# A change to a kernel

A Trainium2 kernel in raw Bass. Each change is traced through the code before it is run; then its result is given, and at the end why.

## The inputs

From the reference program:

~~~python
D_MODEL = 1024
BATCH = 1
SEQ = 1024
DEPTH = 1
HG_HEADS = 4
HG_DK = 128
HG_DV = 128
HG_WIDTH = HG_HEADS * HG_DK
HG_CHUNK = 64
DA_HEADS = 4
DA_HEAD = 64
DA_VDIM = 2 * DA_HEAD
DA_QK_WIDTH = DA_HEADS * 2 * DA_HEAD
DA_WIDTH = DA_HEADS * DA_VDIM
Q_BLOCK = 128
ROPE_THETA = 10000.0
N_GROUPS = 4
EXPERTS_PER_GROUP = 8
N_EXPERTS = N_GROUPS * EXPERTS_PER_GROUP
TOP_K = 2
D_FF_EXPERT = 512
MOE_BLOCK = 128
EPS = 1e-6
IN_COLS = 4 * HG_WIDTH + 2 * DA_QK_WIDTH + DA_WIDTH + 2 * D_MODEL
HEAD_DIM = 64
MIX_WIDTH = D_MODEL
A_HEADS = (MIX_WIDTH // 2) // HEAD_DIM
A_KV_HEADS = 2
A_GROUP = A_HEADS // A_KV_HEADS
B_HEADS = (MIX_WIDTH // 2) // HEAD_DIM
WINDOW = 128
BLOCK = 128
D_FF = 4 * D_MODEL
A_Q_W = A_HEADS * HEAD_DIM
A_KV_W = A_KV_HEADS * HEAD_DIM
B_W = B_HEADS * HEAD_DIM
IN_SPLITS = tuple(np.cumsum([A_Q_W, A_KV_W, A_KV_W, B_W, B_W, B_W]).tolist())
IN_WIDTH = A_Q_W + 2 * A_KV_W + 3 * B_W + B_HEADS
_drawn_inputs = setup_inputs
def setup_inputs(seed=0):
    out = dict(first_inputs(seed))
    for name, value in second_inputs(seed + 1).items():
        if name != "x":
            out[name + "_2"] = value
    return out
def setup_inputs(seed=0):
    import zlib
    import numpy as np
    out = dict(_drawn_inputs(seed))
    spreads = {}
    factors = {'hg_out_norm': 3.116,
     'b_router_group': 3.491,
     'attn_norm_g_2': 5.658,
     'q_norm_a_2': 8.0,
     'k_norm_a_2': 8.0,
     'sink_logits_2': 193.978,
     'q_norm_b_2': 8.0,
     'k_norm_b_2': 8.0,
     'mlp_norm_g_2': 3.506}
    for name, (base, spread) in spreads.items():
        noise = np.random.default_rng([zlib.crc32(name.encode()), seed]).standard_normal(out[name].shape)
        drawn = base * np.exp(spread * noise) if base else spread * noise
        out[name] = __import__('jax').numpy.asarray(drawn.astype(out[name].dtype))
    for name, factor in factors.items():
        out[name] = (out[name] * factor).astype(out[name].dtype)
    return out
~~~

## The kernel

This version passes the check below. Parts that the changes do not touch are left out, as marked.

~~~python
from contextlib import ExitStack
import math
import numpy as np
import concourse.bass as bass
import concourse.mybir as mybir
from concourse.alu_op_type import AluOpType as ALU
ACT = mybir.ActivationFunctionType
AX = mybir.AxisListType
F32, F32R, BF16, I32 = mybir.dt.float32, mybir.dt.float32r, mybir.dt.bfloat16, mybir.dt.int32
P = 128
S, D = 1024, 1024
NT, ND = S // P, D // P
N = 512
EPS = 1e-6
KB = 1024
HG_H, HG_D, CHUNK = 4, 128, 64
NCH = S // CHUNK
DA_H, DA_D = 4, 64
# ... lines 19 to 26 left out
HD, AH, AKV, BH = 64, 8, 2, 8
BAUG = HD + 4 + 2 * NT
# ... lines 29 to 49 left out
    def at(self, name, kb, shape, dt=F32):
        self.n += 1
        return self.nc.alloc_sbuf_tensor_at(f"{name}_{self.n}", list(shape), dt, offset=self.base + (int(kb * KB) + 31) // 32 * 32)
RINGS, CONST, ACTS, FREE, XRES = 0, 24, 32, 96, 175
class Env:
    def __init__(self, nc, ctx, dram):
        self.nc, self.ctx, self.d, self.nsem = nc, ctx, dram, 0
        base = (nc.sbuf_base + 31) // 32 * 32
        ctx.enter_context(nc.sbuf_tensor("arena", [P, 207 * KB // 4], F32))
        self.mem = Mem(nc, base)
        self.pair = [ctx.enter_context(nc.psum_tensor(f"banks{i}", [P, 2 * N], F32)) for i in range(4)]
        self.bank = [self.pair[i // 2][:, i % 2 * N:i % 2 * N + N] for i in range(8)]
        at = self.mem.at
# ... lines 63 to 68 left out
        self.ident = at("ident", CONST, [P, P])
# ... lines 70 to 74 left out
    def sem(self, name):
        self.nsem += 1
        self.sems.append(self.nc.alloc_semaphore(name=f"{name}_{self.nsem}"))
        return self.sems[-1]
# ... lines 79 to 86 left out
def norm_rows(v, gain, load_from=None, experts=False):
    nc, at, sem, d = v.nc, v.mem.at, v.sem, v.d
# ... lines 89 to 100 left out
    rows_in = [sem(f"rows_in{t}") for t in range(NT)] if experts or load_from is not None else None
# ... lines 102 to 114 left out
    def sync(sp, first_weights):
        if experts:
            rows_of = d["y"].rearrange("(k t p) c -> t p k c", p=P, t=NT)
        def load_rows(t):
            if load_from is not None:
                sp.dma_start(v.xres[:, t, :], load_from[t * P:(t + 1) * P, :]).then_inc(rows_in[t], 16)
            if experts:
                if t >= SLOTS:
                    sp.wait_ge(added, t - SLOTS + 1)
                sp.dma_start(y[:, t % SLOTS, :, :], rows_of[t, :, 0:TOPK, :]).then_inc(rows_in[t], 16)
# ... lines 125 to 144 left out
    def scalar(act, first_weights):
        def weigh_first(tiles):
            for t in tiles:
                act.wait_ge(rows_in[t], 16)
# ... lines 149 to 152 left out
        for g, tiles in enumerate(groups):
            if experts and g + 1 < HALF_GROUPS:
                weigh_first(groups[g + 1])
            for t in tiles:
                if experts:
                    act.wait_ge(added, t + 1)
                elif load_from is not None:
                    act.wait_ge(rows_in[t], 16)
# ... lines 161 to 169 left out
    def vector(dve):
        _, then = chain(dve, link)
        def add_experts(tiles):
            for t in tiles:
                dve.wait_ge(rows_in[t], 16)
# ... lines 175 to 180 left out
        def evacuate_lo(t):
            for h in range(2):
                n = 2 * t + h
                dve.wait_ge(hi_done, n + 1)
                dve.tensor_tensor(lo_of(h, t), tr_bank(n), hi_of(h, t).bitcast(F32), ALU.subtract).then_inc(lo_done, 1)
# ... lines 186 to 210 left out
    def turn(pe, t):
        pe.wait_ge(xs_done, t + 1)
        for h in range(2):
# ... lines 214 to 216 left out
            for c in range(4):
                k = 4 * h + c
                last = pe.transpose(tr_banks(n)[:, c * P:(c + 1) * P], xs[:, t % XS, k * P:(k + 1) * P], v.ident[:, :])
# ... lines 220 to 231 left out
        self.after = None
        self.units = NT if kind == "nat" else 2 * (cols // P)
def dense_stage(v, tiles, dve_program, act_steps=None, act_after=None, sp_before=None, sp_steps=None, sems=None, prelude=None):
    nc, sem = v.nc, v.sem
# ... lines 236 to 242 left out
    with nc.Block() as block:
# ... lines 244 to 298 left out
        def _(pool):
            def low(pool, i):
                cols = turns[i][0].cols
                pool.wait_ge(hi_done, i + 1)
                pool.tensor_tensor(v.w_lo[:, i % RING, :cols], v.w_raw[:, i % RING, :cols],
                                   v.w_hi[:, i % RING, :cols].bitcast(F32), ALU.subtract).then_inc(lo_done, 1)
# ... lines 305 to 361 left out
class Heads:
    def __init__(self, v, name, dst, heads, at_kb):
        at, sem = v.mem.at, v.sem
        self.dst, self.h = dst, heads
        self.sq = at(name + "_sq", at_kb, [P, heads * HD])
        self.ss = at(name + "_ss", at_kb + 2, [P, NT, heads])
        self.rt = at(name + "_rt", at_kb + 2.25, [P, NT, heads])
        self.r = at(name + "_r", at_kb + 2.5, [P, NT, heads])
        self.tmp = at(name + "_tmp", at_kb + 2.75, [P, NT, heads])
        self.ms_done, self.rt_done = sem(name + "_ms"), sem(name + "_rt")
    def take(self, dve, then, bank, t, free):
        x = self.dst(t)
        src = bank.rearrange("p (h d) -> p h d", h=self.h)
        dve.tensor_copy(x, src).then_inc(free, 1)
# ... lines 376 to 392 left out
def rotate(dve, done, then, x, cos, sin, tmp, turned):
    half = HD // 2
# ... lines 395 to 403 left out
    done(dve.tensor_tensor(x1, t[0], t[1], ALU.subtract))
    dve.tensor_tensor(x2, t[2], t[3], ALU.add).then_inc(turned, 1)
HG_W, DA_W = HG_H * HG_D, DA_H * 2 * DA_D
COL = dict(zip(("hq", "hf", "hi", "hog", "dq", "dk", "dv", "gate_hg", "gate_da"),
               np.cumsum([0] + [HG_W] * 4 + [DA_W] * 3 + [D]).tolist()))
def block1_tensors(v):
    at = v.mem.at
    v.hqT = at("hqT", FREE, [P, HG_H, S])
    v.hfT = at("hfT", FREE + 16, [P, HG_H, S])
    v.hv = at("hv", FREE + 32, [P, NT, HG_W])
# ... lines 414 to 421 stand in the diff
    def __init__(self, v):
        at, sem = v.mem.at, v.sem
        self.v = v
# ... lines 425 to 441 left out
        same = [m for m in range(n) if self.bank_of(m) == self.bank_of(n) and (m < 2 * HG_BLOCKS) == (n < 2 * HG_BLOCKS)]
# ... lines 443 to 453 left out
    def low(self, pool, b):
        pool.wait_ge(self.hi_done, b + 1)
        pool.tensor_tensor(self.lo[b % 2][:, :, :], self.raw_of(b), self.hi[b % 2][:, :, :].bitcast(F32), ALU.subtract).then_inc(self.lo_done, 1)
# ... lines 457 to 481 left out
        b, half = divmod(n, 2)
        sp.wait_ge(self.read, n + 1)
        sp.dma_start(self.v.d["gateT"][b // ND, b % ND, :, half * N:half * N + N], self.staged[:, n % 2, :]).then_inc(self.stored[n % 2], 16)
def project1_stage(v):
    nc, at, sem, d = v.nc, v.mem.at, v.sem, v.d
    act_ops = (v.act_hi, v.act_lo)
    w_in = d["w_in"]
    order = ["dq", "dv", "dk", "hf", "hog", "hq", "hi"]
# ... lines 490 to 494 left out
    q_heads = Heads(v, "dq", lambda t: v.dq[:, t, :].rearrange("p (h d) -> p h d", d=DA_D), 8, temps)
    k_heads = Heads(v, "dk", lambda t: v.dk[:, t, :].rearrange("p (h d) -> p h d", d=DA_D), 8, temps + 3)
# ... lines 497 to 499 left out
    cos, sin = at("cos", 29, [P, NT, DA_D // 2]), at("sin", 30, [P, NT, DA_D // 2])
    gains = at("gains", 28, [P, 2, DA_D])
# ... lines 502 to 506 left out
    def load_tables(sp):
        sp.dma_start(cos[:, :, :], d["rope_cos"].rearrange("(t p) c -> p t c", p=P)).then_inc(tables, 16)
        sp.dma_start(sin[:, :, :], d["rope_sin"].rearrange("(t p) c -> p t c", p=P)).then_inc(tables, 16)
        sp.dma_start(gains[:, 0, :], d["da_q_norm"].broadcast_to([P, DA_D])).then_inc(tables, 16)
        sp.dma_start(gains[:, 1, :], d["da_k_norm"].broadcast_to([P, DA_D])).then_inc(tables, 16)
# ... lines 512 to 531 left out
    def keep_queries(act):
        act.wait_ge(turned_in, NT)
        act.dma_start(rows_of(d["dq"]), v.dq[:, :, :]).then_inc(kept, 16)
    def keep_keys(act):
        act.wait_ge(turned_in, 2 * NT)
        act.dma_start(rows_of(d["dk"]), v.dk[:, :, :]).then_inc(kept, 16)
# ... lines 538 to 540 left out
    after(index["dq"], 6, q_heads.root)
    after(index["dk"], 6, k_heads.root)
# ... lines 543 to 551 left out
    def dve_program(dve):
        done, then = chain(dve, link)
# ... lines 554 to 559 left out
        def norm(name, heads, gain, before, meanwhile=None):
            n = 8 * index[name]
            for t in range(NT):
                dve.wait_ge(ready, n + t + 1)
                heads.take(dve, then, v.bank[t][:, :], t, free)
            dve.wait_ge(free, n + NT)
            for t in range(NT):
                heads.stat(dve, then, t)
            heads.mean(dve)
            heads.inverse(dve, then)
            for t in range(NT):
                heads.scale(dve, then, t, gains[:, gain, :])
                rotate(dve, done, then, heads.dst(t), cos[:, t, :], sin[:, t, :], rot, turned_in)
# ... lines 573 to 576 left out
        then(dve.tensor_scalar(gains[:, 0, :], gains[:, 0, :], DA_D ** -0.5, None, ALU.mult))
        norm("dq", q_heads, 0, 0, lambda: copy("dv", lambda b: v.dv[:, b, :]))
        norm("dk", k_heads, 1, NT)
        copy("hq", lambda b: v.hqT[:, b % 4, (b // 4) * N:(b // 4) * N + N])
        copy("hi", lambda b: v.hv[:, b, :])
    dense_stage(v, tiles, dve_program, steps, act_after, sp_before=load_tables, sp_steps={len(tiles) - 1: [first_gate_weights]}, sems=(ready, free),
                prelude=norm_rows(v, d["norm_mix"], load_from=d["x"]))
def hgrn_stage(v):
    nc, at, sem, d = v.nc, v.mem.at, v.sem, v.d
# ... lines 586 to 588 left out
    q_dec = [at(f"q_dec{i}", o + 8 + 4 * i, [P, S]) for i in range(2)]
    b_ = at("b", o + 24, [P, S])
    k_rows = at("k_rows", o + 28, [P, NT, P])
    scT = at("scT", o + 32, [P, 2, NT, CHUNK])
    st = at("state", o + 36, [P, NCH, P])
    keep = at("keep", o + 44, [P, S])
    small = o + 48
    causal = at("causal", small, [P, CHUNK], I32)
    lb = at("lb", small + 0.25, [P, 2, HG_H])
    lbt = at("lbt", small + 0.375, [P, 4, HG_H])
    dec = at("dec", small + 0.5, [P, 2, NCH])
    ssum, root, inv, itmp = (at(f"o_{n}", small + 0.75 + 0.125 * i, [P, HG_H, NT]) for i, n in enumerate(("ssum", "root", "inv", "tmp")))
    raw_first_free = small + 2
    consts, link, lb_exp, sig = sem("consts"), sem("dve_link"), sem("lb_exp"), sem("sig")
    f_done, ln_done, to_exp, exps, ops = sem("f_done"), sem("ln_done"), sem("to_exp"), sem("exps"), sem("operands")
    scores, scT_done, tr_done, rows_done = sem("scores"), sem("scT_done"), sem("tr_done"), sem("rows_done")
    u_done, state_done, o_done = sem("u_done"), sem("state_done"), sem("o_done")
# ... lines 606 to 612 stand in the diff
    def head(x, h):
        return x[:, :, h * HG_D:(h + 1) * HG_D]
    def by_tile(x):
        return x.rearrange("p (t c) -> p t c", c=HG_D)
    def own_sum(c):
        return v.bank[(2, 3)[c % 2]][:, (c // 2 % 4) * P:(c // 2 % 4 + 1) * P]
    with nc.Block() as block:
        @block.sync
        def _(sp):
            gates.load(sp, 1)
            sp.dma_start(keep[:, :], d["chunk_keep"].broadcast_to([P, S])).then_inc(consts, 16)
            sp.dma_start(causal[:, :], d["causal_st"]).then_inc(consts, 16)
            with nc.allow_non_contiguous_dma("lower bounds by partition"):
                sp.dma_start(lbt[:, 0:2, :], d["hg_lb"].rearrange("r (h p) -> p r h", p=P)).then_inc(consts, 16)
# ... lines 627 to 635 stand in the diff
        def _(act):
            def log(h):
                act.wait_ge(f_done, h + 1)
                act.activation(v.hfT[:, h, :], v.hfT[:, h, :], ACT.Ln).then_inc(ln_done, 1)
            def exponentials(h):
                act.wait_ge(to_exp, 2 * h + 1)
                act.activation(q_rel[:, :], k_rel[:, :], ACT.Exp).then_inc(exps, 1)
                act.activation(q_dec[h % 2][:, :], b_[:, :], ACT.Exp).then_inc(exps, 1)
# ... lines 644 to 710 left out
        def _(pool):
            pool.memset(scT[:, :, :, :], 0.0).then_inc(zero, 1)
# ... lines 713 to 720 left out
            for h in range(HG_H):
                pool.wait_ge(normed, h + 1)
                pool.dma_start(d["o_hg"][:, h * HG_D:(h + 1) * HG_D].rearrange("(t p) c -> p t c", p=P), head(v.hv, h)).then_inc(v.hg_kept, 16)
        @block.vector
        def _(dve):
            done, then = chain(dve, link)
            def lower_bounds():
                dve.wait_ge(consts, 48)
                then(dve.tensor_tensor(lb[:, 0, :], lbt[:, 0, :], lbt[:, 1, :], ALU.max))
                dve.tensor_tensor(lbt[:, 2:4, :], lbt[:, 0:2, :], lb[:, 0:1, :].broadcast_to([P, 2, HG_H]), ALU.subtract).then_inc(lb_exp, 1)
# ... lines 731 to 739 left out
            def sums(h):
# ... lines 741 to 743 left out
                mid, end = (b[:, :, c:c + 1].broadcast_to([P, NCH, CHUNK]) for c in (CHUNK // 2 - 1, CHUNK - 1))
                dve.tensor_tensor(by_chunk(k_rel[:, :]), b, mid, ALU.subtract).then_inc(to_exp, 1)
                dve.tensor_tensor(by_chunk(k_end[:, :]), end, b, ALU.subtract).then_inc(to_exp, 1)
            def operands(h):
                q, e_b = v.hqT[:, h, :], q_dec[h % 2]
                dve.wait_ge(exps, 4 * h + 2)
                dve.wait_ge(f_done, h + 1)
                then(dve.tensor_copy(dec[:, h % 2, :], by_chunk(e_b[:, :])[:, :, CHUNK - 1:CHUNK].rearrange("p c o -> p (c o)")))
# ... lines 752 to 757 left out
            def causal_scores(h):
# ... lines 759 to 763 left out
                dve.copy_predicated(scT[:, h % 2, :, :], causal[:, :].unsqueeze(1).broadcast_to([P, NT, CHUNK]),
                                    v.bank[4][:, :].rearrange("p (t c) -> p t c", t=NT)).then_inc(scT_done, 1)
            def states(h, half):
                dve.wait_ge(u_done, 2 * h + half + 1)
                for c in range(8 * half, 8 * half + 8):
                    u = own_sum(c)
                    if c == 0:
                        if h:
                            dve.wait_ge(o_done, 2 * h)
                        ins = dve.tensor_copy(st[:, 0, :], u)
                    else:
                        dve.wait_ge(state_done, NCH * h + c)
                        ins = dve.scalar_tensor_tensor(out=st[:, c, :], in0=st[:, c - 1, :], scalar=dec[:, h % 2, c:c + 1], in1=u,
                                                       op0=ALU.mult, op1=ALU.add)
                    ins.then_inc(state_done, 1)
            def gated(h):
                dve.wait_ge(hog_in[h], 16)
                for half in range(2):
                    dve.wait_ge(o_squared, 2 * h + half + 1)
                    t = slice(4 * half, 4 * half + 4)
                    dve.tensor_tensor(head(v.hv, h)[:, t, :], v.bank[6 + half][:, :].rearrange("p (t c) -> p t c", t=4),
# ... lines 785 to 789 left out
            def norms(n, h0, h1):
# ... lines 791 to 794 left out
                for h in range(h0, h1):
                    x = head(v.hv, h)
# ... lines 797 to 831 left out
        def _(pe):
            v.gate_matmuls = gates.matmuls(pe)
            done = [0]
            def fill(n):
                for _ in range(n):
                    next(v.gate_matmuls)
# ... lines 838 to 843 stand in the diff
                pe.wait_ge(ops, 4 * h + 3)
                if h:
                    pe.wait_ge(scT_done, h)
                for c in range(NCH):
                    t = slice(c * CHUNK, (c + 1) * CHUNK)
                    mm = pe.matmul(v.bank[4][chunk_rows(c), c // 2 * CHUNK:(c // 2 + 1) * CHUNK],
# ... lines 850 to 852 left out
                for half in range(2):
                    if h or half:
                        pe.wait_ge(rows_done, 2 * h + half)
                    for t in range(4):
                        tt = 4 * half + t
                        mm = pe.transpose(v.bank[0][:, t * P:(t + 1) * P], k_end[:, tt * P:(tt + 1) * P], v.ident[:, :])
                    mm.then_inc(tr_done, 1)
                for half in range(2):
# ... lines 861 to 863 left out
                    if n:
                        pe.wait_ge(state_done, 8 * n)
                    for c in range(8 * half, 8 * half + 8):
                        r = chunk_rows(c)
                        mm = pe.matmul(own_sum(c), k_rows[r, c // 2, :], v.hv[r, c // 2, hc], start=True, stop=True)
                    mm.then_inc(u_done, 1)
                pe.wait_ge(scT_done, h + 1)
                for half in range(2):
# ... lines 872 to 884 stand in the diff
    for c0 in range(0, nk, N):
        c = slice(c0, min(c0 + N, nk))
        pe.matmul(pair[:, c], q_hi, k_hi[:, c], start=True, stop=False)
        mm = pe.matmul(pair[:, c], q_both, k_both[:, c], start=False, stop=(c.stop < nk))
    return pe.matmul(pair[:, nk - P:nk], v.ident_bf[:, :], v.mask_bf[:, :], start=False, stop=True)
def diff_attention_stage(v):
    nc, at, sem, d = v.nc, v.mem.at, v.sem, v.d
    gates = v.gates
    dv = at("dv_rows", FREE, [P, NT, DA_W])
# ... lines 894 to 914 stand in the diff
    turned_low, turned_high, low_read, high_read = sem("turned_low"), sem("turned_high"), sem("low_read"), sem("high_read")
    weighed, weigh_read, squared = sem("weighed"), sem("weigh_read"), sem("squared")
    sum_done, root_done = sem("sum_done"), sem("root_done")
    units = [(i, h) for i in range(NT) for h in range(DA_H)]
    n_units = len(units)
    highs = np.cumsum([0] + [int(i >= 4) for i, _ in units]).tolist()
    LOW, HIGH = v.bank[4], v.bank[5]
# ... lines 922 to 925 left out
    total = np.cumsum([FIRST_FILL] + [x for pair in fills for x in pair]).tolist()
# ... lines 927 to 929 left out
    def half_rows(a):
        return slice(a * DA_D, (a + 1) * DA_D)
# ... lines 932 to 934 left out
    with nc.Block() as block:
        @block.sync
        def _(sp):
            sp.dma_start(lam_in[:, :, :], d["da_lambda"].rearrange("(o a) c -> o a c", o=1).broadcast_to([P, 4, DA_D])).then_inc(lam_loaded, 16)
            with nc.allow_non_contiguous_dma("gains by partition"):
                sp.dma_start(v.out_gains[:, 0:1], d["hg_out_norm"].rearrange("o p -> p o")).then_inc(lam_loaded, 16)
                sp.dma_start(v.out_gains[:, 1:2], d["da_out_norm"].rearrange("o p -> p o")).then_inc(lam_loaded, 16)
            for t in range(NT):
# ... lines 943 to 953 stand in the diff
                    gates.store(sp, n)
        def tile_of(x, t):
            return x[:, :, t * P:(t + 1) * P]
        def heads(bank, r):
            return bank[r, :].rearrange("p (h t) -> p h t", h=DA_H)
        def out_of(p):
            return v.bank[6][:, p % 2 * P:p % 2 * P + P]
        @block.scalar
        def _(act):
            def prepare(t):
                act.wait_ge(tr_ready, 2 * t + 1)
                for a in range(2):
                    r, other = half_rows(a), half_rows(1 - a)
                    act.activation(q_dup[t % 2][r, a, :, :], heads(LOW, r), ACT.Copy).then_inc(q_split, 1)
                    act.activation(q_dup[t % 2][other, a, :, :], heads(LOW, r), ACT.Copy).then_inc(q_split, 1)
                act.wait_ge(tr_ready, 2 * t + 2)
                for a in range(2):
                    r = half_rows(a)
                    act.activation(tile_of(k_both[r, a], t), heads(HIGH, r), ACT.Copy).then_inc(k_high, 1)
            def turn_out(p):
# ... lines 974 to 977 left out
                act.activation(aT[:, p % 2, :c], LOW[:, :c], ACT.Copy).then_inc(low_read, 1)
            def out(p):
# ... lines 980 to 982 left out
                if p == 0:
                    act.wait_ge(v.hg_kept, 16 * HG_H)
                if p:
                    act.wait_ge(squared, p)
                x, scale = out_of(p), inv[:, p % 4, 0:1]
# ... lines 988 to 997 left out
            for p, (i, h) in enumerate(units):
                nk = (i + 1) * P
                for j, a in enumerate(SIDES):
# ... lines 1001 to 1007 left out
                    act.activation(probs[:, p % 2, a, :nk], v.pair[a][:, :nk], ACT.Exp, bias=nmax[:, p % 4, a:a + 1],
# ... lines 1009 to 1022 left out
            out(n_units - 1)
            act.wait_ge(sum_done, 1)
            act.activation(root[:, :, :], ssum[:, :, :], ACT.Sqrt).then_inc(root_done, 1)
            for i in range(2):
# ... lines 1027 to 1032 stand in the diff
        def _(dve):
            done, then = chain(dve, link)
            def prepare(t):
# ... lines 1036 to 1042 stand in the diff
                    dve.tensor_tensor(tile_of(k_both[other, a], t), heads(HIGH, r), tile_of(k_both[r, a], t).bitcast(F32), ALU.subtract).then_inc(k_low, 1)
            def mix(p):
                s, nk = p % 4, (units[p][0] + 1) * P
                dve.wait_ge(exped, 2 * p + 2)
# ... lines 1047 to 1060 left out
            pairs = lam_in[:, :, :].rearrange("p (a b) c -> p a b c", b=2)
# ... lines 1062 to 1066 left out
            then(dve.tensor_tensor(lam[:, 2:3], lam[:, 1:2], lam[:, 0:1], ALU.subtract))
            then(dve.tensor_scalar(lam[:, 3:4], lam[:, 2:3], -LAM_INIT, None, ALU.add))
            for p, (i, h) in enumerate(units):
                nk = (i + 1) * P
                for j, a in enumerate(SIDES):
                    dve.wait_ge(scored, 2 * p + j + 1)
                    dve.tensor_reduce(nmax[:, p % 4, a:a + 1], v.pair[a][:, :nk], AX.X, ALU.max, negate=True).then_inc(maxed, 1)
# ... lines 1074 to 1083 left out
            dve.tensor_scalar(ssum[:, :, :], ssum[:, :, :], 1.0 / (2 * DA_D), EPS, ALU.mult, ALU.add).then_inc(sum_done, 1)
            dve.wait_ge(root_done, 1)
            inverse_root(dve, then, v.da_rinv[:, :, :], ssum[:, :, :], root[:, :, :], itmp[:, :, :])
        @block.tensor
        def _(pe):
            def fill(n):
# ... lines 1090 to 1112 stand in the diff
                    pe.wait_ge(low_read, p + 1)
                    if highs[p + 1]:
                        pe.wait_ge(high_read, highs[p + 1])
            def turn(p):
# ... lines 1117 to 1119 left out
                for j in range(i + 1):
                    bank, c = (LOW, HIGH)[j // 4], slice(j % 4 * P, (j % 4 + 1) * P)
                    mm = pe.transpose(bank[:, c], probs[:, p % 2, 0, j * P:(j + 1) * P], v.ident[:, :])
# ... lines 1123 to 1126 left out
            def weigh(p):
# ... lines 1128 to 1133 left out
                for j in range(i + 1):
                    mm = pe.matmul(out_of(p), aT[:, p % 2, j * P:(j + 1) * P], dv[:, j, h * P:(h + 1) * P],
# ... lines 1136 to 1139 left out
            for p in range(n_units):
# ... lines 1141 to 1143 left out
                if t:
                    pe.wait_ge(q_low, 2 * t + 2)
# ... lines 1146 to 1159 left out
def turn_rows(v, chunk, order=None, load=None, gains=None, scale=None):
    nc, sem = v.nc, v.sem
    order = order or [(t, h) for t in range(NT) for h in range(2)]
    turned, hi_done, lo_done = sem("turned"), sem("hi_done"), sem("lo_done")
    rows_in = [sem(f"turn_rows_in{t}") for t in range(NT)] if load else None
# ... lines 1165 to 1170 left out
    def sync(sp):
        if load:
            for t in range(NT):
                load(sp, t).then_inc(rows_in[t], 16)
# ... lines 1175 to 1179 left out
    def vector(dve):
# ... lines 1181 to 1183 left out
        for n in range(2 * NT):
# ... lines 1185 to 1188 left out
            if gains is None:
                dve.tensor_tensor(part(v.act_lo, n), bank(n), hi, ALU.subtract).then_inc(lo_done, 1)
            else:
                g = order[n][1]
                dve.scalar_tensor_tensor(out=part(v.act_lo, n), in0=bank(n), scalar=gains[:, g:g + 1], in1=hi,
                                         op0=ALU.mult, op1=ALU.subtract).then_inc(lo_done, 1)
    def tensor(pe):
        for n in range(2 * NT):
# ... lines 1197 to 1199 left out
            if load and h == 0:
                pe.wait_ge(rows_in[t], 16)
            if scale and h == 1:
                pe.wait_ge(scaled, t + 1)
            for c in range(4):
                mm = pe.transpose(v.bank[n % 8][:, c * P:(c + 1) * P], chunk(t, 4 * h + c), v.ident[:, :])
            mm.then_inc(turned, 1)
    return Prelude(sync, scalar, vector, tensor, [(hi_done, 2 * NT), (lo_done, 2 * NT)])
def branch_stage(v):
    nc, at, sem, d = v.nc, v.mem.at, v.sem, v.d
# ... lines 1210 to 1217 left out
    for g in range(D // W):
        c0, c1 = g * W, (g + 1) * W
        tiles += group("tr", d["w_branch_hg"], HG_W // P, c0, c1, act, 0, 0)
        tiles += group("tr", d["w_branch_da"], DA_W // P, c0, c1, act, HG_W // P, 4)
# ... lines 1222 to 1252 left out
        done, then = chain(dve, link)
# ... lines 1254 to 1272 left out
    def low(dve, i):
# ... lines 1274 to 1276 left out
        dve.tensor_tensor(v.mix_lo[:, c, t], m[:, i % 2, :], v.mix_hi[:, c, t].bitcast(F32), ALU.subtract).then_inc(lo_done, 1)
# ... lines 1278 to 1281 left out
    def scale_da(dve, t):
        x = v.o_da[:, t, :].rearrange("p (h c) -> p h c", h=DA_H)
        return dve.tensor_tensor(x, x, v.da_rinv[:, t, :].unsqueeze(2).broadcast_to([P, DA_H, 2 * DA_D]), ALU.mult)
# ... lines 1285 to 1289 left out
    nc, sem = v.nc, v.sem
# ... lines 1291 to 1310 left out
    at, sem = v.mem.at, v.sem
# ... lines 1312 to 1320 left out
def load_expert_tile(v, sp, e, c, kind):
    r, half = c % EXPERT_TILES, c % 2
    src = v.d[kind][bass.ds(e, 1), :, :].rearrange("o (p k) n -> p (o k n)", p=P)
    sp.dma_start(v.w_raw_e[r][:, :], src[:, half * EXPERT_COLS:(half + 1) * EXPERT_COLS]).then_inc(v.w_landed[r], 16)
def router_stage(v):
    nc, at, sem, d = v.nc, v.mem.at, v.sem, v.d
# ... lines 1327 to 1348 left out
    B = [at(f"small{i}", f + 43 + 0.25 * i, [P, NT * NE8]) for i in range(12)]
    cmp_ = at("cmp", f + 48, [P, NSLOT_BLK * NE])
    before = at("before", f + 57, [P, NT + 1, NE])
# ... lines 1352 to 1367 left out
    with nc.Block() as block:
# ... lines 1369 to 1424 left out
        def _(dve):
# ... lines 1426 to 1468 left out
            dve.tensor_tensor(grid(B[0], NG), G, g_top.unsqueeze(2).broadcast_to([P, NT, NG]), ALU.subtract).then_inc(x_exp, 1)
# ... lines 1470 to 1483 left out
            dve.tensor_tensor(B[10][:, 0:NT], ms[:, :], ss[:, :], ALU.subtract).then_inc(x_exp, 1)
# ... lines 1485 to 1511 left out
            then(dve.tensor_tensor(more, upto, more, ALU.subtract))
# ... lines 1513 to 1528 left out
            then(dve.tensor_tensor(base[:, :], dest[:, :], row_f[:, :], ALU.subtract))
# ... lines 1530 to 1550 left out
        def _(pe):
            def turn(t):
                pe.wait_ge(xs_done, t + 1)
                for h in range(2):
# ... lines 1555 to 1557 left out
                    for c in range(4):
                        k = 4 * h + c
                        mm = pe.transpose(v.bank[n % 4][:, c * P:(c + 1) * P], xs[:, t % XS, k * P:(k + 1) * P], v.ident[:, :])
# ... lines 1561 to 1582 left out
def experts_stage(v):
    nc, at, sem, d = v.nc, v.mem.at, v.sem, v.d
# ... lines 1585 to 1609 left out
    with nc.Block() as block:
# ... lines 1611 to 1733 left out
        def _(dve):
            n_loops = loops(dve)
            def low(i, c):
                dve.wait_ge(hi_done, PAIR * i + c + 1)
                dve.tensor_tensor(lo[c % SLOTS][:, :], raw[c % TILES][:, :], hi[c % SLOTS][:, :].bitcast(F32), ALU.subtract).then_inc(lo_done, 1)
            def x_low(p, count):
                for h in range(2):
                    dve.wait_ge(x_hi, count + h + 1)
                    dve.tensor_tensor(xT[p][1][:, 4 * h:4 * h + 4, :], b_x[h].rearrange("p (k t) -> p k t", t=P),
                                      xT[p][0][:, 4 * h:4 * h + 4, :].bitcast(F32), ALU.subtract).then_inc(x_lo, 1)
# ... lines 1744 to 1747 left out
            def h_low(b):
                dve.wait_ge(hidT_hi, b + 1)
                dve.tensor_tensor(hidT[1][:, :, :], b_hT[:, :].rearrange("p (k t) -> p k t", t=P), hidT[0][:, :, :].bitcast(F32),
                                  ALU.subtract).then_inc(hidT_lo, 1)
# ... lines 1752 to 1781 left out
        def _(pe):
# ... lines 1783 to 1787 left out
            def turn_x(p):
                rows_ = xg[p][:, :].rearrange("p (c k) -> p k c", k=KD)
                for h in range(2):
                    for k in range(4 * h, 4 * h + 4):
                        mm = pe.transpose(b_x[h][:, k % 4 * P:(k % 4 + 1) * P], rows_[:, k, :], v.ident[:, :])
# ... lines 1793 to 1800 left out
            def turn_h(b):
                pe.wait_ge(hid_done, b + 2)
                rows_ = hid[:, :].rearrange("p (c k) -> p k c", k=KF)
                for k in range(KF):
                    mm = pe.transpose(b_hT[:, k * P:(k + 1) * P], rows_[:, k, :], v.ident[:, :])
# ... lines 1806 to 1853 left out
    at = v.mem.at
# ... lines 1855 to 1862 left out
def project2_stage(v):
    nc, at, sem, d = v.nc, v.mem.at, v.sem, v.d
# ... lines 1865 to 1875 left out
    def heads_of(name, dst, heads):
        return Heads(v, name, dst, heads, CONST + 4)
    plain = "p (h d) -> p h d"
    heads = {"kva": heads_of("ka", lambda t: v.kvf[:, t, 0:AKV * HD].rearrange(plain, d=HD), AKV),
# ... lines 1880 to 1898 left out
    for name, h in heads.items():
        steps.setdefault(8 * (index[name] + 1) + (4 if name == "kva" else 6), []).append(h.root)
    def dve_program(dve):
        done, then = chain(dve, link)
# ... lines 1903 to 1916 left out
        then(dve.scalar_tensor_tensor(out=dif[:, :, :], in0=u[:, :, :], scalar=-1.0, in1=e[:, :, :], op0=ALU.add, op1=ALU.subtract))
# ... lines 1918 to 1920 left out
        then(dve.tensor_tensor(corr[:, :, :], corr[:, :, :], z[:, :, :], ALU.subtract))
        then(dve.tensor_tensor(v.log_f[:, :, :], v.log_f[:, :, :], corr[:, :, :], ALU.add))
        for i, name in enumerate(("kva", "qa", "qb", "kb")):
            h, g = heads[name], index[name]
# ... lines 1925 to 1964 left out
def attention2_stage(v):
    nc, at, sem, d = v.nc, v.mem.at, v.sem, v.d
    k_hi, k_both = at("kb_hi", ACTS, [P, BH, S], F32R), at("kb_both", ACTS + 32, [P, BH, S], F32R)
# ... lines 1968 to 1975 left out
    small = CONST + 2
    upto, ones = at("upto", small, [P, P]), at("ones", small + 0.5, [P, P])
    sinks = at("sinks", small + 1, [P, AH])
    mraw, nmax, snk, sums, inv = (at(n, small + 1.25 + 0.125 * i, [P, 4, 4]) for i, n in enumerate(("mraw", "nmax", "snk", "sums", "inv")))
    c_hi = at("c_hi", small + 2, [P, NT, BH], F32R)
    c_lo = at("c_lo", small + 2.25, [P, NT, BH])
# ... lines 1982 to 1991 left out
    LOW, HIGH = v.bank[4], v.bank[5]
# ... lines 1993 to 1996 left out
    alibi_in, tr_ready, prep_act, prep_dve = sem("alibi_in"), sem("tr_ready"), sem("prep_act"), sem("prep_dve")
# ... lines 1998 to 2013 left out
    with nc.Block() as block:
# ... lines 2015 to 2021 left out
        def _(act):
            def prepare(t, step):
                for b, bank in enumerate((LOW, HIGH)):
                    act.wait_ge(tr_ready, 2 * STEPS * t + 2 * step + b + 1)
                    heads = slice(4 * b, 4 * b + 4)
                    if step == 0:
                        moves = ((q_hi[t % 2][0:BAUG, heads, :], bank, slice(0, BAUG)), (q_both[t % 2][TOP, heads, :], bank, TOP))
                    elif step == 1:
                        moves = ((k_hi[0:BAUG, heads, tile(t)], bank, slice(0, BAUG)), (k_both[BOTTOM, heads, tile(t)], bank, TOP))
# ... lines 2031 to 2034 left out
                    for dst, src, r in moves:
                        act.activation(dst, blocks(src, r), ACT.Copy).then_inc(prep_act, 1)
            def turn_out(p):
# ... lines 2038 to 2041 left out
                act.activation(aT[:, p % 2, :c], LOW[:, :c], ACT.Copy).then_inc(low_read, 1)
            for step in range(AT_ONCE):
                prepare(0, step)
            for p, u in enumerate(units):
# ... lines 2046 to 2054 left out
                else:
# ... lines 2056 to 2059 left out
                    act.activation(q[:, :u.width], v.pair[p % 2][:, :u.width], ACT.Exp, bias=nmax[:, s, 0:1],
# ... lines 2061 to 2066 left out
        def _(dve):
            done, then = chain(dve, link)
            def prepare(t, step):
                for b, bank in enumerate((LOW, HIGH)):
                    heads = slice(4 * b, 4 * b + 4)
                    if step < 2:
                        dve.wait_ge(prep_act, prepared(t, step)[0] - 2 + 2 * b)
                    if step == 0:
                        lo, hi = q_both[t % 2][BOTTOM, heads, :], q_both[t % 2][TOP, heads, :]
                    elif step == 1:
                        lo, hi = k_both[TOP, heads, tile(t)], k_hi[TOP, heads, tile(t)]
                    if step < 2:
                        dve.tensor_tensor(lo, blocks(bank, TOP), hi.bitcast(F32), ALU.subtract).then_inc(prep_dve, 1)
# ... lines 2080 to 2103 left out
            dve.tensor_tensor(upto[:, :], upto[:, :], v.ident[:, :], ALU.add).then_inc(upto_set, 1)
# ... lines 2105 to 2112 left out
            then(dve.tensor_tensor(c_lo[:, :, :], own, hi, ALU.subtract))
# ... lines 2114 to 2121 left out
            dve.tensor_tensor(v.qb[:, :, :, HD + 4 + NT:], R[:, :, :, :], R_hi[:, :, :, :].bitcast(F32), ALU.subtract).then_inc(columns, 1)
# ... lines 2123 to 2126 left out
            for p, u in enumerate(units):
                dve.wait_ge(scored, p + 1)
                s, q = p % 4, probs[:, p % 3, :]
                if u.window:
# ... lines 2131 to 2135 left out
                    for a in range(HALF):
                        c = slice(a * u.keys, (a + 1) * u.keys)
                        ins = dve.tensor_tensor_reduce(q[:, c], v.pair[p % 2][:, c], alibi[u.g][:, a, 2 * P - u.keys:], 1.0, -3.0e38,
# ... lines 2139 to 2143 left out
                else:
                    dve.tensor_reduce(nmax[:, s, 0:1], v.pair[p % 2][:, :u.width], AX.X, ALU.max, negate=True).then_inc(maxed, 1)
# ... lines 2146 to 2157 left out
        def _(pe):
# ... lines 2159 to 2162 left out
            def prepare(t, step):
                for b, bank in enumerate((LOW, HIGH)):
                    if step < 2:
                        src, n = (v.qb, v.kb)[step], BAUG
                        parts = [src[:, t, 4 * b + a, :] for a in range(4)]
# ... lines 2168 to 2171 left out
                    for a, x in enumerate(parts):
                        mm = pe.transpose(bank[0:n, a * P:(a + 1) * P], x, v.ident[:, :])
                    mm.then_inc(tr_ready, 1)
# ... lines 2175 to 2178 left out
            def scores(p):
# ... lines 2180 to 2188 left out
                pair, s = v.pair[p % 2], u.i % 2
                if u.window:
                    for a in range(HALF):
                        mm = pe.matmul(pair[:, a * u.keys:(a + 1) * u.keys], qaT[u.g][:, a, :], kaT[:, (u.i + 1) * P - u.keys:(u.i + 1) * P],
                                       start=True, stop=True)
                else:
                    mm = split_scores(pe, v, pair, q_hi[s][0:BAUG, u.h, :], k_hi[0:BAUG, u.h, :], q_both[s][:, u.h, :], k_both[:, u.h, :], u.width)
# ... lines 2196 to 2201 left out
            def turn(p):
# ... lines 2203 to 2205 left out
                for c in range(0, u.width, P):
                    bank = (LOW, HIGH)[c // N]
                    mm = pe.transpose(bank[:, c % N:c % N + P], probs[:, p % 3, c:c + P], v.ident[:, :])
# ... lines 2209 to 2250 left out
def mlp_stage(v):
    nc, at, sem, d = v.nc, v.mem.at, v.sem, v.d
# ... lines 2253 to 2294 left out
    def dve_program(dve):
        def low(i):
            k, t = place(i)
            dve.wait_ge(hi_done, i + 1)
            dve.tensor_tensor(hid[1][:, k, t], sq[:, i % SLOTS, :], hid[0][:, k, t].bitcast(F32), ALU.subtract).then_inc(lo_done, 1)
# ... lines 2300 to 2323 left out
def constants_stage(v):
    nc, d = v.nc, v.d
    loaded, made = v.sem("constants"), v.sem("constants_bf")
    with nc.Block() as block:
        @block.sync
        def _(sp):
            sp.dma_start(v.ident[:, :], d["ident"]).then_inc(loaded, 16)
            sp.dma_start(v.mask_f[:, :], d["mask"]).then_inc(loaded, 16)
        @block.vector
        def _(dve):
            dve.wait_ge(loaded, 32)
            dve.tensor_copy(v.ident_bf[:, :], v.ident[:, :]).then_inc(made, 1)
            dve.tensor_copy(v.mask_bf[:, :], v.mask_f[:, :]).then_inc(made, 1)
def program(nc, dram, out, until=99, dump=None):
    with ExitStack() as ctx:
        d = dict(dram)
        for name, shape, dt in (("gateT", (2, ND, P, S), F32), ("hog", (S, HG_W), F32), ("o_hg", (S, HG_W), F32),
                                ("dq", (S, DA_W), F32), ("dk", (S, DA_W), F32), ("dv", (S, DA_W), F32), ("xn", (S, D), F32),
# ... lines 2342 to 2359 left out
    half = DA_D // 2
# ... lines 2361 to 2406 left out
~~~

## The check

Each version is built for the chip and then run in the instruction-level simulator with its race detector on. The run must end, and the outputs must be finite and agree with the reference within bounds. A version can fail by a data race, a semaphore race, a deadlock, NaN or inf, wrong values, a read of memory that it has not written, or a refusal by the build. The simulator fills memory that was never written with NaN and refuses most reads of bytes that still belong to an earlier tile. The race detector takes semaphore waits and drains, with what follows from them, as order. Queue order serves between TensorE's matmuls and transposes, except in the row-tile case below; on another engine it does not order a compute instruction's write after an earlier compute instruction's read, whatever the distance. It also counts as data races, when nothing orders them, two engines on one PSUM bank and 32-partition quadrant, reads included; two matmuls from different row tiles of one tiling mode into one bank and quadrant; and two Pool instructions in which different Q7 cores both read or both write the same 16 partitions, the cores being counted from each operand's start partition. A wait on an engine's compute instruction covers its earlier compute instructions. Most reads of SBUF or PSUM bytes last written under another tensor's name are refused, padding included.

## Change 1, to the kernel above

~~~diff
--- before.py
+++ after.py
@@ -414,8 +414,8 @@
     v.dq = at("dq", FREE + 48, [P, NT, DA_W])
     v.dk = at("dk", FREE + 64, [P, NT, DA_W])
     v.dv = at("dv", FREE + 80, [P, NT, DA_W])
-    v.dq_rows = at("dq_rows", FREE + 103, [P, 2, DA_W])
-    v.dk_rows = at("dk_rows", FREE + 107, [P, 2, DA_W])
+    v.dq_rows = at("dq_rows", FREE + 107, [P, DA_W])
+    v.dk_rows = at("dk_rows", FREE + 109, [P, DA_W])
 GATE_BLOCKS, HG_BLOCKS = 2 * ND, ND
 BLOCK_MM = 3 * ND
 class GateColumns:
@@ -606,7 +606,7 @@
     o_squared, o_gated = sem("o_squared"), sem("o_gated")
     sum_done, root_done, normed, zero = sem("sum_done"), sem("root_done"), sem("normed"), sem("zero")
     hog_in = [sem(f"hog_in{i}") for i in range(HG_H)]
-    v.hg_kept, v.rows_in = sem("hg_kept"), [sem(f"qk_rows_in{i}") for i in range(2)]
+    v.hg_kept, v.rows_in = sem("hg_kept"), sem("qk_rows_in")
     FILL = [(84, 10, 16, 10, 12)] + 3 * [(20, 10, 16, 10, 12)]
     def by_chunk(x):
         return x.rearrange("p (c t) -> p c t", t=CHUNK)
@@ -627,9 +627,8 @@
             for b in range(HG_BLOCKS):
                 gates.load(sp, b + 2)
                 if b == HG_BLOCKS - 2:
-                    for t in range(2):
-                        sp.dma_start(v.dq_rows[:, t, :], d["dq"][t * P:(t + 1) * P, :]).then_inc(v.rows_in[t], 16)
-                        sp.dma_start(v.dk_rows[:, t, :], d["dk"][t * P:(t + 1) * P, :]).then_inc(v.rows_in[t], 16)
+                    sp.dma_start(v.dq_rows[:, :], d["dq"][0:P, :]).then_inc(v.rows_in, 16)
+                    sp.dma_start(v.dk_rows[:, :], d["dk"][0:P, :]).then_inc(v.rows_in, 16)
                 for n in (2 * b, 2 * b + 1):
                     gates.store(sp, n)
         @block.scalar
@@ -838,6 +837,8 @@
                 done[0] += n
             def chunk_rows(c):
                 return slice(c % 2 * CHUNK, c % 2 * CHUNK + CHUNK)
+            def out_of(c):
+                return v.bank[6 + c // 8][chunk_rows(c), c // 2 % 4 * P:(c // 2 % 4 + 1) * P]
             for h in range(HG_H):
                 hc = slice(h * P, (h + 1) * P)
                 fill(FILL[h][0])
@@ -872,13 +873,16 @@
                     fill(FILL[h][3 + half])
                     if h:
                         pe.wait_ge(o_gated, 2 * h - 1 + half)
-                    for c in range(8 * half, 8 * half + 8):
-                        r, tt = chunk_rows(c), c // 2
-                        out = v.bank[6 + half][r, (tt % 4) * P:(tt % 4 + 1) * P]
-                        mm = pe.matmul(out, scT[r, h % 2, tt, :], v.hv[r, tt, hc], start=True, stop=(c == 0))
-                        if c:
-                            pe.wait_ge(state_done, NCH * h + c)
-                            mm = pe.matmul(out, q_dec[h % 2][:, c * CHUNK:(c + 1) * CHUNK], st[:, c - 1, :], start=False, stop=True)
+                    mine = range(8 * half, 8 * half + 8)
+                    for tt in range(4 * half, 4 * half + 4):
+                        pair = (2 * tt, 2 * tt + 1)
+                        for c in pair:
+                            r = chunk_rows(c)
+                            pe.matmul(out_of(c), scT[r, h % 2, tt, :], v.hv[r, tt, hc], start=True, stop=(c == 0))
+                        for c in pair:
+                            if c:
+                                pe.wait_ge(state_done, NCH * h + c)
+                                mm = pe.matmul(out_of(c), q_dec[h % 2][:, c * CHUNK:(c + 1) * CHUNK], st[:, c - 1, :], start=False, stop=True)
                     mm.then_inc(o_done, 1)
             fill(2 * HG_BLOCKS * BLOCK_MM - done[0])
 def split_scores(pe, v, pair, q_hi, k_hi, q_both, k_both, nk):
@@ -894,21 +898,22 @@
     aT = at("aT", FREE + 16, [P, 2, S])
     q_at = (FREE + 24, FREE + 96)
     q_dup = [at(f"q_dup{i}", q_at[i], [P, 2, DA_H, P], F32R) for i in range(2)]
-    q_lo = [at(f"q_lo{i}", q_at[i] + 4, [P, DA_H, P], F32R) for i in range(2)]
+    q_lo = [at(f"q_lo{i}", q_at[i] + 4, [P, 2, DA_H, P], F32R) for i in range(2)]
     o = at("o_da", FREE + 32, [P, NT, DA_W])
     v.o_da = o
     k_both = at("k_both", FREE + 48, [P, 2, DA_H, S], F32R)
     probs = at("probs", FREE + 80, [P, 2, 2, S])
-    small = FREE + 30
+    small = FREE + 104
     lam = at("lam", small, [P, 4])
     nmax, sums, inv, coef = (at(n, small + 0.125 + 0.125 * i, [P, 4, 2]) for i, n in enumerate(("nmax", "sums", "inv", "coef")))
     ssum, root, itmp = (at(f"oda_{i}", small + 0.625 + 0.125 * i, [P, NT, DA_H]) for i in range(3))
     junk = at("junk", small + 1, [P, 2 * DA_D])
     v.da_rinv = at("da_rinv", CONST + 6, [P, NT, DA_H])
     v.out_gains = at("out_gains", CONST + 6.125, [P, 2])
-    lam_in = at("lam_in", FREE + 102, [P, 4, DA_D])
+    lam_in = at("lam_in", FREE + 106, [P, 4, DA_D])
     lam_pr = at("lam_pr", CONST + 6.25, [P, 2, DA_D])
     link, lam_loaded, lam_dot, lam_exp = sem("dve_link"), sem("lam_loaded"), sem("lam_dot"), sem("lam_exp")
+    q_zero = sem("q_lo_zero")
     tr_ready, q_split, k_high, q_low, k_low = sem("tr_ready"), sem("q_hi"), sem("k_hi"), sem("q_lo"), sem("k_lo")
     dv_in = [sem(f"dv_in{t}") for t in range(NT)]
     scored, maxed, exped, mixed = sem("scored"), sem("maxed"), sem("exped"), sem("mixed")
@@ -943,11 +948,11 @@
                 sp.dma_start(dv[:, t, :], d["dv"][t * P:(t + 1) * P, :]).then_inc(dv_in[t], 16)
             gates.load(sp, HG_BLOCKS + 2)
             for p, (i, h) in enumerate(units):
-                if h == 2 and i + 2 < NT:
-                    t = i + 2
-                    sp.wait_ge(tr_ready, 2 * i + 2)
-                    sp.dma_start(v.dq_rows[:, t % 2, :], d["dq"][t * P:(t + 1) * P, :]).then_inc(v.rows_in[t % 2], 16)
-                    sp.dma_start(v.dk_rows[:, t % 2, :], d["dk"][t * P:(t + 1) * P, :]).then_inc(v.rows_in[t % 2], 16)
+                t = i + 2 if h == 2 else 1
+                if p == 0 or h == 2 and t < NT:
+                    sp.wait_ge(tr_ready, 2 * t)
+                    sp.dma_start(v.dq_rows[:, :], d["dq"][t * P:(t + 1) * P, :]).then_inc(v.rows_in, 16)
+                    sp.dma_start(v.dk_rows[:, :], d["dk"][t * P:(t + 1) * P, :]).then_inc(v.rows_in, 16)
                 for n in done_by[p]:
                     if n % 2 == 0 and n // 2 + 3 < GATE_BLOCKS:
                         gates.load(sp, n // 2 + 3)
@@ -1027,6 +1032,10 @@
                 act.wait_ge(gates.stored[i], 16 * GATE_BLOCKS)
         @block.gpsimd
         def _(pool):
+            for i in range(2):
+                for a in range(2):
+                    pool.memset(q_lo[i][half_rows(1 - a), a, :, :].bitcast(F32), 0.0).then_inc(q_zero, 1)
+                    pool.wait_ge(q_zero, 2 * i + a + 1)
             for b in range(HG_BLOCKS, GATE_BLOCKS):
                 gates.low(pool, b)
         @block.vector
@@ -1036,7 +1045,7 @@
                 dve.wait_ge(q_split, 4 * t + 4)
                 for a in range(2):
                     r = half_rows(a)
-                    dve.tensor_tensor(q_lo[t % 2][r, :, :], heads(LOW, r), q_dup[t % 2][r, a, :, :].bitcast(F32), ALU.subtract).then_inc(q_low, 1)
+                    dve.tensor_tensor(q_lo[t % 2][r, a, :, :], heads(LOW, r), q_dup[t % 2][r, a, :, :].bitcast(F32), ALU.subtract).then_inc(q_low, 1)
                 dve.wait_ge(k_high, 2 * t + 2)
                 for a in range(2):
                     r, other = half_rows(a), half_rows(1 - a)
@@ -1090,23 +1099,24 @@
                 for _ in range(n):
                     next(v.gate_matmuls)
             def prepare(t):
-                pe.wait_ge(v.rows_in[t % 2], 32 * (t // 2 + 1))
+                pe.wait_ge(v.rows_in, 32 * (t + 1))
                 for bank, src in ((LOW, v.dq_rows), (HIGH, v.dk_rows)):
                     for h in range(DA_H):
-                        mm = pe.transpose(bank[:, h * P:(h + 1) * P], src[:, t % 2, h * P:(h + 1) * P], v.ident[:, :])
+                        mm = pe.transpose(bank[:, h * P:(h + 1) * P], src[:, h * P:(h + 1) * P], v.ident[:, :])
                     mm.then_inc(tr_ready, 1)
             def scores(p):
                 i, h = units[p]
                 if h == 0:
                     pe.wait_ge(q_low, 2 * i + 2)
                     pe.wait_ge(k_low, 2 * i + 2)
+                if h == 0 and i < 2:
+                    pe.wait_ge(q_zero, 2 * i + 2)
                 if i == 4 and h == 0:
                     pe.wait_ge(gates.read, gates.drop_to)
                 for j, a in enumerate(SIDES):
                     if p:
                         pe.wait_ge(exped, 2 * (p - 1) + j + 1)
-                    r = half_rows(a)
-                    split_scores(pe, v, v.pair[a], q_dup[i % 2][:, a, h, :], k_both[:, a, h, :], q_lo[i % 2][r, h, :], k_both[r, a, h, :],
+                    split_scores(pe, v, v.pair[a], q_dup[i % 2][:, a, h, :], k_both[:, a, h, :], q_lo[i % 2][:, a, h, :], k_both[:, a, h, :],
                                  (i + 1) * P).then_inc(scored, 1)
             def free_banks(p):
                 if p >= 0:
~~~

### Trace

1. Hunks in order.
 - block1_tensors: `dq_rows` goes to FREE+107 and `dk_rows` to FREE+109, each `[P, DA_W]`, one slot instead of two.
 - hgrn semaphores: `v.rows_in` becomes one semaphore instead of two.
 - hgrn sync: only tile 0 of dq and dk is prefetched, at `b == HG_BLOCKS - 2`.
 - hgrn PE: `out_of(c)` is added, and the banks 6/7 matmuls are reordered by pairs of chunks.
 - attention tensors: `q_lo` doubles to `[P, 2, DA_H, P]`, `small` moves to FREE+104, `lam_in` moves to FREE+106, and `q_zero` is new.
 - attention sync: the row loads wait on `tr_ready` at `2 * t`, with one extra load at p == 0.
 - Pool: four memsets into `q_lo`.
 - DVE: the low part goes to `q_lo[.][r, a]`.
 - PE: the `rows_in` wait becomes 32(t+1), a `q_zero` wait is added, and the second score matmul contracts over 128 rows.

2. Space, in KiB from FREE = 96. `q_dup[0]` is 2·4·128·4 B = 4 KiB, at 24..28. `q_lo[0]` is now also 4 KiB, at 28..32, and `o_da` starts at 32. `k_both` is 32 KiB at 48..80, and `probs` 16 KiB at 80..96. `q_dup[1]` takes 96..100 and `q_lo[1]` 100..104. `lam` and the small tensors lie in 104..105, and `junk` (512 B) in 105..105.5. `lam_in` (4·64·4 = 1024 B) takes 106..107. `dq_rows` (2048 B) takes 107..109 and `dk_rows` 109..111. The end is 96+111 = 207 KiB = 211968 B, exactly the arena's 207·1024, and equal to the old end 107+4. The old `small` at 30 would lie inside the new `q_lo[0]`, but it has moved. No overlap is left among the printed tensors.

3. Does anything from hgrn still use 100..107? The old row prefetch wrote 103..111 at the same point, so a gate load in flight there at b = 6 or 7 would have collided already. The old `q_lo[1]` and `lam_in` used 100..103 in attention. The hgrn Pool stores to `o_hg` read `v.hv` at 32..48, which none of the new writes touch. The outstanding tile 0 loads land in 107..111. The placement of the gate raw blocks is left out, but no new byte range lies outside those the old version claimed.

4. The hgrn output matmuls. For tt = 0 the order is scT c=0 (rows 0..63, out partitions 0..63 of bank 6, start, stop), scT c=1 (rows 64..127, out partitions 64..127, start), then the state product for c=1 only, after `state_done` 16h+1. For tt = 1: scT 2, scT 3, state 2 after 16h+2, state 3 after 16h+3. The last pair, tt = 7, ends with c = 15. `mm` is bound in every half, and `o_done` rises on the last matmul.
 Does the start of the odd chunk clear bits of the open even group? The Trainium skill's PSUM page puts the clear at bank × written quadrants. The even chunk writes quadrants 0 and 1, the odd one 2 and 3, so they are independent. The next tt starts in the same quadrants only after the preceding pair has received its state products, and it uses other columns. Data already complete is not cleared.

5. Row tiles: do two of them meet in one bank and quadrant? K=64 tiles at row 0 always write partitions 0..63, and those at row 64 always write 64..127. The state products use all 128 rows, which is another tiling mode. `c % 2` fixes both row and output, so no pair of differing row tiles shares a quadrant.
 Deadlock here? `states` needs `u_done`, issued earlier on PE, and `o_done` 2h from the previous head. Moving an odd scT matmul before a state wait adds no dependence. Its inputs `scT` and `v.hv` were already available, since PE waits `scT_done` h+1 above. The `o_gated` wait still precedes the whole half. Closed.

6. The row loads. Tile 0: two DMAs bring `rows_in` to 32, and `prepare(0)` waits 32. At p = 0, `t = 1`, SP waits `tr_ready` 2, loads tile 1 and the total reaches 64. At p = 2 (i=0, h=2), t = 2 and the wait is 4. At i = 3, t = 5 and the wait is 10. At i = 5, t = 7 and the wait is 14. At i = 6, t = 8 is refused. Tiles 1 to 7 are loaded once each. For p with h ≠ 2 and p ≠ 0 nothing is issued.
 Could different increments meet one wait? Tile t is issued only after `tr_ready` 2t, which follows `prepare(t-1)`'s wait for 32t. At most two DMAs are in flight and the wait needs both in full. The skill's DMA page warns about partial counts shared between transfers; here 32(t+1) is the sum of every increment issued so far, so no partial count passes.

7. Overwrite of the single slot: `tr_ready` rises to 2t-1 after the four dq transposes and to 2t after the four dk ones. SP's wait at 2t therefore covers all readers of tile t-1 in both buffers. Closed by `sp.wait_ge(tr_ready, 2 * t)`.

8. Can this stricter wait cycle? The call sites of `prepare` in the PE loop are left out. The q_dup slots t%2 suggest `prepare(i+1)` during block i. SP then waits at unit 4i+2 for `prepare(i+1)`, whose rows were issued at unit 4(i-1)+2 (or p = 0). If the call is in the first units of block i, the wait is already met. If it is at h = 3, SP stalls about one unit, and PE reaches h = 3 provided the gate stream does not need the held store. Gate loads run three blocks ahead through `n // 2 + 3`, and staging has two slots. Eight blocks spread over 32 units give about two units per half block, so one unit of delay fits. The exact fills are not printed; no printed line forms a cycle.

9. The zero halves. Pool writes, for i=0,a=0, partitions 64..127 of [a=0], then 0..63 of [a=1], then the same for i=1. Waits of 1, 2, 3, 4 follow each memset, so consecutive Pool instructions, `gates.low` from partition 0 included, are ordered despite the shift of cores. DVE writes `[r, a]`, the complementary partitions, so there is no overlap and every byte of `q_lo` is written under its own name. PE waits 2 for block 0 and 4 for block 1; later blocks follow on the same engine. Nothing later overwrites those zeros. Pool depends on nothing to run the memsets, so the new wait cannot stall.

10. Arithmetic: `q_dup` (high in both halves) times `k_both` gives qh·kh + qh·kl. The second product was q_lo[r]·k_hi[r]. It is now that plus 0·k_lo in the other rows, which PE may read because `k_low` 2i+2 was waited. `k_both` is fully written up to column (i+1)·P by ACT and DVE. The value is unchanged. DVE's rewrite of `q_lo` for t+2 still follows PE transposes issued after block t's matmuls, by `tr_ready` and then `q_split`.

11. Operand legality: the Pool memset touches SBUF only, starting at partition 0 or 64. It writes an F32 view of an F32R tensor that a matmul then reads. Whether the builder demands an F32R producer is not something the Trainium skill says; zero is exact in either form. K=128 is within the array, and both operands start at partition 0.

12. Weighing: no fault follows from the printed lines. The riskiest new access is the DMA into the single `dq_rows`/`dk_rows` slot, closed by `sp.wait_ge(tr_ready, 2 * t)`. Next is PE's read of the zero halves, closed by `pe.wait_ge(q_zero, 2 * i + 2)`. The residual risks are the unseen `prepare` call sites and the F32 view of the memset. The forecast is a pass.

Verdict before the run: it passes the check (chance of passing: 72 in 100).

### Result

The version passed the check. It also gave the right result on a Trainium2 chip.

## Why change 1 passed

A near version failed with a data race:

~~~text
RaceCondition: Serialization hazard (Pool instruction with Q7 core 0 writing SBUF partitions 64-79 then Pool instruction with Q7 core 4 writing SBUF partitions 64-79): the earlier instruction is Pool instruction #89 and engine Pool is only synchronized with Pool instructions through #86 when the current instruction issues; two Q7 cores both reading, or both writing, the same 16 SBUF partitions at the same time can corrupt data and hang the Pool engine (seen on trn2 hardware). Make the Pool engine wait for the earlier instruction's completion before it issues the current one.
Earlier instruction:
[cut]
~~~

From that version to this one:

~~~diff
--- before.py
+++ after.py
@@ -1036,4 +1036,5 @@
                 for a in range(2):
                     pool.memset(q_lo[i][half_rows(1 - a), a, :, :].bitcast(F32), 0.0).then_inc(q_zero, 1)
+                    pool.wait_ge(q_zero, 2 * i + a + 1)
             for b in range(HG_BLOCKS, GATE_BLOCKS):
                 gates.low(pool, b)
~~~

The easiest place to break was the Pool queue. The memset for `a = 0` writes `half_rows(1)`, partitions 64 to 127, so its start partition is 64 and core 0 serves 64-79. The next different kind of work is `gates.low`, whose output `self.lo[b % 2][:, :, :]` starts at partition 0, so core 4 serves 64-79. Nothing in its `pool.wait_ge(self.hi_done, b + 1)` is shown to wait for a memset.

The near version lacks only `pool.wait_ge(q_zero, 2 * i + a + 1)`. Its message names core 0 and then core 4 writing partitions 64-79, with Pool synchronized only through #86 when the later instruction issues. #89 is then a memset with start 64, and the later instruction is likely the first `gates.low`; the message does not name that pair in code. The two memset halves are disjoint, so the memsets alone do not give this pair.

With the line, the last wait, for 4, covers all four memsets before `gates.low` issues. The deciding rule is in the message and the check: two Pool instructions in which different Q7 cores both read, or both write, the same 16 partitions need a completion wait or an explicit drain between them. The Trainium skill's GPSIMD page agrees that consecutive Pool instructions are no barrier.

The trace in hindsight. The forecast was right. Step 9 decided it: it names the shift of cores between the memsets and `gates.low`, and the waits for 1, 2, 3 and 4 that order them. Step 8 rested on left-out `prepare` call sites and fills ("The exact fills are not printed"), and step 3 on the left-out placement of the gate buffers. The pass settles both for the simulator, and step 11's doubt about the F32 view of the memset for the build. The chip run gave the right result too. Step 12 ranked the row slot as riskiest, while the near version broke at the Pool memsets.

To carry over. When a change adds a Pool instruction whose operand starts at another partition than its neighbours' operands, count the Q7 cores from each start partition and look for a Pool wait on the earlier instruction's completion before the later one issues.
